# A change to a kernel

A Trainium2 kernel in raw Bass. Each change is traced through the code before it is run; then its result is given, and at the end why.

## The inputs

From the reference program:

~~~python
D_MODEL = 1024
BATCH = 1
SEQ = 512
DEPTH = 2
DEC_BATCH = 8
DEC_SEQ = 1
PAST_LEN = 4096
PAGE_SIZE = 128
N_EVEN = (DEPTH + 1) // 2
N_ODD = DEPTH // 2
EPS = 1e-6
A_HEADS = 4
A_WIDTH = D_MODEL // 2
A_DK = A_WIDTH // A_HEADS
A_DV = A_DK
A_CONV = 4
A_CHUNK = 64
B_HEAD = 64
B_WIDTH = D_MODEL // 2
B_HEADS = B_WIDTH // B_HEAD
B_LORA_W = 64
B_LORA_A = 64
B_LORA_G = 128
B_SHIFT_WIDTH = 3 * B_WIDTH + B_LORA_W + B_LORA_A + B_LORA_G
B_LN_EPS = 64e-5
EVEN_PROJ = 4 * A_WIDTH + 2 * A_HEADS + B_SHIFT_WIDTH
C_DK = 128
C_DV = 128
C_HEADS = D_MODEL // C_DK
C_WIDTH = C_HEADS * C_DK
C_CHUNK = 32
P_HEADS = 8
P_NKEYS = 128
P_NEXPERTS = P_NKEYS * P_NKEYS
P_DKEY = 256
P_TOPK = 16
P_BLOCK = 64
kernel_name = 'hybrid_mlstm_rwkv7_hgrn2_peer_step'
~~~

The reference program's inputs, by name, type and shape:

~~~text
x_prompt: float32 [1, 512, 1024]
x_sample: float32 [8, 1, 1024]
c_prompt: float32 [1, 1024]
c_sample: float32 [8, 1024]
state_mlstm_C: float32 [1, 8, 4, 128, 128]
state_mlstm_n: float32 [1, 8, 4, 128]
state_mlstm_m: float32 [1, 8, 4]
state_mlstm_conv: float32 [1, 8, 3, 1024]
state_rwkv_S: float32 [1, 8, 8, 64, 64]
state_rwkv_shift: float32 [1, 8, 1, 1792]
state_hgrn_S: float32 [1, 8, 8, 128, 128]
norm_mix_g: float32 [2, 1024]
norm_ffn_g: float32 [2, 1024]
norm_final_g: float32 [1024]
ada_w: float32 [2, 1024, 6144]
ada_b: float32 [2, 6144]
even_w_in: float32 [1, 1024, 3848]
even_w_out: float32 [1, 1024, 1024]
mlstm_conv_w: float32 [1, 4, 1024]
mlstm_conv_b: float32 [1, 1024]
mlstm_gate_b: float32 [1, 8]
mlstm_norm_g: float32 [1, 512]
rwkv_mu: float32 [1, 1792]
rwkv_w0: float32 [1, 512]
rwkv_w2: float32 [1, 64, 512]
rwkv_a0: float32 [1, 512]
rwkv_a2: float32 [1, 64, 512]
rwkv_g2: float32 [1, 128, 512]
rwkv_k_k: float32 [1, 512]
rwkv_k_a: float32 [1, 512]
rwkv_r_k: float32 [1, 512]
rwkv_ln_g: float32 [1, 512]
rwkv_ln_b: float32 [1, 512]
odd_w_in: float32 [1, 1024, 4096]
odd_w_out: float32 [1, 1024, 1024]
hgrn_lb_logits: float32 [1, 1024]
hgrn_norm_g: float32 [1, 128]
peer_w_q: float32 [2, 1024, 2048]
peer_keys: float32 [2, 8, 2, 128, 128]
peer_u: float32 [2, 16384, 1024]
peer_v: float32 [2, 16384, 1024]
~~~

## The kernel

This version passes the check below. Parts that the changes do not touch are left out, as marked.

~~~python
from contextlib import ExitStack
import numpy as np
import concourse.bass as bass
from concourse import mybir
from concourse.alu_op_type import AluOpType as ALU
ACT = mybir.ActivationFunctionType
AX = mybir.AxisListType.X
F32 = mybir.dt.float32
F32R = mybir.dt.float32r
U32 = mybir.dt.uint32
P = 128
D = 1024
# ... lines 13 to 26 left out
NK, NH, TOPK = 128, 8, 16
# ... lines 28 to 30 left out
        self.sem = s.ctx.enter_context(s.nc.semaphore(name))
        self.base = 0
    def at(self, n):
        return self.base + n
# ... lines 35 to 49 left out
        for i, (at, size) in enumerate(self.free):
# ... lines 51 to 62 left out
        for at, n in self.free:
# ... lines 64 to 157 left out
        for src, at in pieces:
# ... lines 159 to 175 left out
        at = 0
# ... lines 177 to 208 left out
    def put(name, src, at=0):
# ... lines 210 to 408 left out
def mlstm_gates(s, e):
# ... lines 410 to 412 left out
    with nc.Block() as block:
# ... lines 414 to 448 left out
        def _(sp):
            sp.wait_ge(s.dve_chain.sem, s.dve_chain.base)
            with nc.allow_non_contiguous_dma("a few stabilisers"):
                sp.dma_start(s.out[4].rearrange("o b h -> h (o b)"), e.m_out[:, 0:1]).then_inc(s.stored.sem, 16)
                sp.dma_start(s.out[11].rearrange("o b h -> h (o b)"), e.m_out[:, 1:1 + B]).then_inc(s.stored.sem, 16)
    s.stored.close(32)
    s.step_dve.close(1)
    s.step_act.close(2)
def mlstm_prompt(s, e):
# ... lines 458 to 461 left out
    with nc.Block() as block:
# ... lines 463 to 527 left out
        def _(sp):
            sp.wait_ge(s.step_dve.sem, s.step_dve.at(1 + DVE_STEPS * TT))
            sp.dma_start(s.out[2].rearrange("o b h k v -> k (o b h) v"), e.C[:, 0]).then_inc(s.stored.sem, 16)
            sp.wait_ge(s.stored.sem, s.stored.at(16))
    s.stored.close(16)
# ... lines 533 to 535 left out
def mlstm_samples(s, e):
    nc = s.nc
    ps = s.ps
    with nc.Block() as block:
        @block.sync
        def _(sp):
# ... lines 542 to 545 left out
            for b in range(B):
                sp.dma_start(s.out[9][0, b].rearrange("h k v -> k h v"), e.Cs[:, b * AH:(b + 1) * AH, :]).then_inc(s.stored.sem, 16)
            sp.wait_ge(s.stored.sem, s.stored.at(16 * B))
# ... lines 549 to 604 left out
    s.stored.close(16 * B)
# ... lines 606 to 651 left out
def residual_projection(s, weight, part, kt=DT):
    nc = s.nc
    g = mod_part(s, part)
# ... lines 655 to 799 left out
def rwkv_samples(s, e):
# ... lines 801 to 819 left out
    with nc.Block() as block:
# ... lines 821 to 850 left out
        def _(sp):
            for b in range(B):
                sp.wait_ge(s.step_dve.sem, s.step_dve.at(b + 1))
                dst = s.out[13][0, b].rearrange("(a e) v k -> e v a k", e=2)
                for par in range(2):
                    sp.dma_start(dst[par], e.S[64 * par:64 * par + 64, b]).then_inc(s.stored.sem, 16)
            sp.wait_ge(s.stored.sem, s.stored.at(32 * B))
    s.stored.close(32 * B)
# ... lines 859 to 899 left out
def rwkv_chunks(s, e):
    nc = s.nc
    ps, xb = s.ps, e.xb
    for quad in range(8):
# ... lines 904 to 910 left out
        with nc.Block() as block:
# ... lines 912 to 983 left out
            def _(dve):
# ... lines 985 to 995 left out
                pair = lambda j, par: ps[:, 3 * par + j // 2, (j % 2) * 256:(j % 2) * 256 + 256].rearrange(
                    "p (i t) -> p i t", i=2)
                def masked(dst, j, m):
                    for par in range(2):
                        ins = v.tensor_tensor(dst[:, 2 * par:2 * par + 2, :], pair(j, par),
# ... lines 1001 to 1062 left out
def rwkv_states(s, e):
    nc = s.nc
    ps, xb = s.ps, e.xb
    with nc.Block() as block:
# ... lines 1067 to 1103 left out
        def _(sp):
            sp.wait_ge(s.step_dve.sem, s.step_dve.at(10))
            sp.dma_start(s.out[6][0, 0].rearrange("h v k -> v h k"), e.Zout[:]).then_inc(s.stored.sem, 16)
            sp.wait_ge(s.stored.sem, s.stored.at(16))
    s.stored.close(16)
# ... lines 1109 to 1190 left out
GT = 16
GJ = 8
TJ = 2
NG = NK // GJ
NEG = -3.0e38
QUADS = T // 4
# ... lines 1197 to 1304 left out
def peer_samples(s, q, layer):
# ... lines 1306 to 1311 left out
    with nc.Block() as block:
        @block.sync
        def _(sp):
# ... lines 1315 to 1319 left out
            sp.dma_start(s.pick_dram.rearrange("t (h k) -> t h k", h=NH).rearrange("t h k -> (t h) k"),
                         r.idx[:]).then_inc(s.stored.sem, 16)
            sp.dma_start(s.pgate_dram.rearrange("t (h k) -> t h k", h=NH).rearrange("t h k -> (t h) k"),
                         r.gate[:, 0, :]).then_inc(s.stored.sem, 16)
            sp.wait_ge(s.stored.sem, s.stored.at(32))
# ... lines 1325 to 1347 left out
        def _(act):
# ... lines 1349 to 1351 left out
            nc.scalar.activation(r.hid[:], r.hid[:], ACT.Gelu_apprx_tanh).then_inc(s.step_act.sem, 1)
        @block.tensor
        def _(pe):
            pe.wait_ge(s.step_dve.sem, s.step_dve.at(4))
            for t in range(B):
                pe.wait_ge(q.vs_loaded[t % 2].sem, q.vs_loaded[t % 2].at(16 * (t // 2 + 1)))
                for k in range(DT):
                    ins = nc.tensor.matmul(ps[:, 0, k * B + t:k * B + t + 1], r.vs[:, t % 2, k * P:(k + 1) * P],
                                           r.hid[:, t:t + 1], start=True, stop=True)
                ins.then_inc(s.step_pe.sem, 1)
        @block.vector
        def _(dve):
# ... lines 1364 to 1387 left out
            link(v.tensor_scalar(r.picked[:, 0, :], r.picked[:, 0, :], float(NK), float(layer * NK * NK), ALU.mult, ALU.add))
# ... lines 1389 to 1393 left out
            for t in range(B):
# ... lines 1395 to 1398 left out
                link(v.tensor_reduce(r.hid[:, t:t + 1], r.prod[:], AX, ALU.add))
# ... lines 1400 to 1402 left out
            v.tensor_tensor(r.hid[:], r.hid[:], r.gateT[:], ALU.mult).then_inc(s.step_dve.sem, 1)
# ... lines 1404 to 1408 left out
    s.stored.close(32)
# ... lines 1410 to 1417 left out
def peer_hidden(s, q, layer):
# ... lines 1419 to 1421 left out
    u_dram = s.io["peer_u"][layer].rearrange("(b p a j) (c f) -> a c p b j f", b=4, p=32, j=TJ, c=4)
    eq4 = lambda ap: ap.rearrange("p h (k a) -> p h k a", a=TOPK)
    gbuf = q.gbuf.rearrange("p (o a t j) -> p o a t j", o=2, t=GT, j=GJ)
    exp_unit, pick_unit, quad_unit = {}, {}, {}
    now = [0]
    def routing(dve):
# ... lines 1428 to 1432 left out
                          ps[:, 6, 0:3 * P].rearrange("p (i t) -> p i t", i=3)).then_inc(q.chosen.sem, 1)
            dve.wait_ge(q.chosen.sem, q.chosen.at(t + 1))
        def onehots(t):
            for k in range(t * P // 4, (t + 1) * P // 4):
                if k >= GATE_RING:
                    dve.wait_ge(q.gates_made.sem, q.gates_made.at(k - GATE_RING + 1))
                for i in range(4):
                    at = slice(4 * k + i, 4 * k + i + 1)
                    v.tensor_scalar(q.row1[:, k % GATE_RING, i, :], s.iota[:], q.choice[:, 0, at], q.choice[:, 2, at],
                                    ALU.is_equal, ALU.mult)
                v.tensor_tensor(q.col1[:, k % GATE_RING], s.iota[:].unsqueeze(1).to_broadcast([P, 4, P]),
                                q.choice[:, 1, 4 * k:4 * k + 4].unsqueeze(2).to_broadcast([P, 4, P]),
                                ALU.is_equal).then_inc(q.onehot.sem, 1)
                quad_unit[k] = now[0]
                yield 2.2
        for t in range(TT):
            dve.wait_ge(q.sc_loaded[t % 2].sem, q.sc_loaded[t % 2].at(16 * (t // 2 + 1)))
            yield from top16_rows(s, dve, q.top[:], q.topi, q.scores[:, t % 2], q.work[:], HC)
            four = [P, NH, TOPK, TOPK]
            top = q.top[:].rearrange("p (h c) a -> p c h a", c=2)
            ins = v.tensor_copy(q.topf[:], q.topi)
            ins.then_inc(q.routed.sem, 1)
            dve.wait_ge(q.routed.sem, q.routed.at(t + 1))
            yield 0.4
            link(v.tensor_tensor(eq4(q.cand[:]), top[:, 0].unsqueeze(3).to_broadcast(four),
                                 top[:, 1].unsqueeze(2).to_broadcast(four), ALU.add))
            yield 2.3
            if t:
                settle(t - 1)
                yield 0.6
            yield from top16_rows(s, dve, q.gate[:], q.pos, q.cand[:], q.work[:], NH)
            link(v.tensor_scalar(q.posa, q.pos, 4, None, ALU.logical_shift_right))
            link(v.tensor_scalar(q.pos, q.pos, 15, None, ALU.bitwise_and))
            v.tensor_copy(q.best[:], q.gate[:, :, 0:1])
            v.tensor_copy(q.ab[:, 0], q.posa)
            link(v.tensor_copy(q.ab[:, 1], q.pos))
            v.tensor_tensor(q.gate[:], q.gate[:], q.best[:].to_broadcast([P, NH, TOPK]),
                            ALU.subtract).then_inc(q.shifted.sem, 1)
            exp_unit[t] = now[0]
            yield 1.5
            topf = q.topf[:].rearrange("p (h c) a -> p c h a", c=2)
            for c in range(2):
                link(v.tensor_tensor(q.cand[:].rearrange("p h (k a) -> p (h k) a", a=TOPK),
                                     q.ab[:, c].rearrange("p h k -> p (h k)").unsqueeze(2).to_broadcast([P, HK, TOPK]),
                                     s.iota[:, 0:TOPK].unsqueeze(1).to_broadcast([P, HK, TOPK]), ALU.is_equal))
                yield 2.3
                link(v.tensor_tensor(eq4(q.cand[:]), eq4(q.cand[:]), topf[:, c].unsqueeze(2).to_broadcast(four), ALU.mult))
                yield 2.3
                if c == 0 and t:
                    dve.wait_ge(q.picks_turned.sem, q.picks_turned.at(t))
                link(v.tensor_reduce(q.picked[:, c, :], q.cand[:].rearrange("p h (k a) -> p (h k) a", a=TOPK),
                                     AX, ALU.add))
                yield 2.3
            dve.wait_ge(q.exped.sem, q.exped.at(t + 1))
            link(v.tensor_reduce(q.best[:, :, 0], q.gate[:], AX, ALU.add))
            link(v.reciprocal(q.best[:], q.best[:]))
            v.tensor_tensor(q.picked[:, 2, :].rearrange("p (h k) -> p h k", h=NH), q.gate[:],
                            q.best[:].to_broadcast([P, NH, TOPK]), ALU.mult).then_inc(q.picks.sem, 1)
            pick_unit[t] = now[0]
            yield 1.0
            if t:
                yield from onehots(t - 1)
        settle(TT - 1)
        yield from onehots(TT - 1)
    def turn(dve, n):
        slot, pair = (n // TJ) % 2, n // TJ
        if n % TJ == 0:
            dve.wait_ge(q.u_loaded[slot].sem, q.u_loaded[slot].at(128 * (pair // 2 + 1)))
        if n >= 2:
            dve.wait_ge(q.u_high.sem, q.u_high.at(n - 1))
            dve.wait_ge(q.u_ready.sem, q.u_ready.at(n - 1))
        nc.vector.transpose(q.uT[:, n % 2].rearrange("p k (b e) -> p k b e", b=4),
                            q.u[:, slot, :, n % TJ, :].rearrange("p b (k i) -> p k b i", i=32)).then_inc(q.turned.sem, 1)
    def high_u(act, n):
        act.wait_ge(q.turned.sem, q.turned.at(n + 1))
        if n >= 3:
            act.wait_ge(q.hidden_sum.sem, q.hidden_sum.at(n - 2))
        nc.scalar.copy(q.uTs[:, n % 3, 0], q.uT[:, n % 2]).then_inc(q.u_high.sem, 1)
    def gelu(act, n):
        act.wait_ge(q.hidden_sum.sem, q.hidden_sum.at(n + 1))
# ... lines 1513 to 1520 stand in the diff
        if k % 4 == 0 and group >= 2:
# ... lines 1522 to 1531 stand in the diff
            work = routing(dve)
            credit = 0.0
            for n in range(NK):
                now[0] = n
                turn(dve, n)
                credit += 3.9
                while credit > 0:
                    spent = next(work, None)
                    if spent is None:
                        break
                    credit -= spent
            now[0] = NK
            for _ in work:
                pass
        @block.gpsimd
        def _(pool):
            for n in range(NK):
                pool.wait_ge(q.u_high.sem, q.u_high.at(n + 1))
                nc.gpsimd.tensor_tensor(q.uTs[:, n % 3, 1], q.uT[:, n % 2], f32(q.uTs[:, n % 3, 0]),
                                        ALU.subtract).then_inc(q.u_ready.sem, 1)
        @block.tensor
        def _(pe):
            mm = nc.tensor.matmul
            for n in range(NK + LEAD + 1):
                if n < NK:
                    pe.wait_ge(q.u_ready.sem, q.u_ready.at(n + 1))
                    if n >= 2:
                        pe.wait_ge(q.gelu_ready.sem, q.gelu_ready.at(n - 1))
                    for k in range(DT):
                        for wp, xp in ((0, 0), (0, 1), (1, 0)):
                            ins = mm(ps[:, n % 2, :], q.uTs[:, n % 3, wp, k, :], q.hs[:, xp, k, :],
                                     start=k == 0 and (wp, xp) == (0, 0), stop=k == DT - 1 and wp == 1)
                    ins.then_inc(q.hidden_sum.sem, 1)
                for t in range(TT):
                    if pick_unit[t] == n + LEAD or (n == 0 and pick_unit[t] < LEAD):
                        pe.wait_ge(q.picks.sem, q.picks.at(t + 1))
                        if t:
                            pe.wait_ge(q.chosen.sem, q.chosen.at(t))
                        for i in range(3):
                            ins = nc.tensor.transpose(ps[:, 6, i * P:(i + 1) * P], q.picked[:, i, :], s.ident[:])
                        ins.then_inc(q.picks_turned.sem, 1)
                for k in range(QUADS):
                    if quad_unit[k] == n + LEAD or (n == 0 and quad_unit[k] < LEAD):
                        pe.wait_ge(q.onehot.sem, q.onehot.at(k + 1))
                        if k >= 4:
                            pe.wait_ge(q.gates_copied.sem, q.gates_copied.at(k - 3))
                        for i in range(4):
                            ins = mm(ps[:, 2 + k % 4, i * P:(i + 1) * P], q.row1[:, k % GATE_RING, i, :],
                                     q.col1[:, k % GATE_RING, i, :], start=True, stop=True)
                        ins.then_inc(q.gates_made.sem, 1)
        @block.scalar
        def _(act):
            for n in range(2):
                high_u(act, n)
            for n in range(NK + LEAD + 2):
                if 1 <= n <= NK:
                    gelu(act, n - 1)
                for t in range(TT):
                    if exp_unit[t] == n + 1:
                        act.wait_ge(q.shifted.sem, q.shifted.at(t + 1))
                        nc.scalar.activation(q.gate[:], q.gate[:], ACT.Exp).then_inc(q.exped.sem, 1)
                for k in range(QUADS):
                    if quad_unit[k] == n + 1:
# ... lines 1595 to 1605 stand in the diff
                    for t in ((0, 1), (2, 3))[pair - 1]:
                        if t >= 2:
                            continue
                        sp.dma_start(q.scores[:, t % 2], s.score_dram[t].rearrange("p (a k) -> p a k", a=HC)).then_inc(
                            q.sc_loaded[t % 2].sem, 16)
                if pair >= 2:
                    sp.wait_ge(q.turned.sem, q.turned.at(TJ * (pair - 1)))
                for j in range(TJ):
                    for c in range(4):
                        sp.dma_start(q.u[32 * c:32 * c + 32, slot, :, j, :], u_dram[pair, c][:, :, j]).then_inc(
                            q.u_loaded[slot].sem, 16)
                for t in (2, 3):
                    if pair == (exp_unit[t - 2] + 4) // TJ:
# ... lines 1619 to 1624 stand in the diff
        sem.close(n)
    for i in range(2):
        q.u_loaded[i].close(128 * NK // TJ // 2)
        q.sc_loaded[i].close(16 * TT // 2)
        q.hid_stored[i].close(16 * NK // 2)
        q.gates_stored[i].close(16 * QUADS // 8)
def peer_outputs(s, q, layer):
    nc = s.nc
    ps = s.ps
    f32 = lambda ap: ap.bitcast(F32)
    v_dram = s.io["peer_v"][layer].rearrange("(i a j) d -> a i j d", a=NK // TJ, j=TJ)
    with nc.Block() as block:
        @block.sync
        def _(sp):
            for n in range(NK):
                if n % GJ == 0:
                    part = (n // GJ) % 2
                    if n >= 2 * GJ:
                        sp.wait_ge(q.gated.sem, q.gated.at(n - GJ))
                    sp.dma_start(q.g[:, part], s.gate_dram[n // GJ]).then_inc(q.g_loaded[part].sem, 16)
                if n % TJ == 0:
                    slot = (n // TJ) % 3
                    if n >= 3 * TJ:
                        sp.wait_ge(q.v_ready.sem, q.v_ready.at(n - 2 * TJ))
                    sp.dma_start(q.v[:, slot], v_dram[n // TJ]).then_inc(q.v_loaded[slot].sem, 16)
                if n >= 4:
                    sp.wait_ge(q.gated.sem, q.gated.at(n - 3))
                sp.dma_start(q.hid[:, n % 4], s.hid_dram[n]).then_inc(q.hid_loaded[n % 4].sem, 16)
        @block.scalar
        def _(act):
            for n in range(NK):
                slot = (n // TJ) % 3
                if n % TJ == 0:
                    act.wait_ge(q.v_loaded[slot].sem, q.v_loaded[slot].at(16 * (n // (3 * TJ) + 1)))
                if n >= 3:
                    act.wait_ge(q.out_sum.sem, q.out_sum.at(n - 2))
                nc.scalar.copy(q.vs[:, n % 3, 0], q.v[:, slot, n % TJ, :]).then_inc(q.v_high.sem, 1)
                act.wait_ge(q.gated.sem, q.gated.at(n + 1))
                nc.scalar.copy(q.ws[:, n % 3, 0], q.w[:, n % 2]).then_inc(q.w_high.sem, 1)
        @block.gpsimd
        def _(pool):
            for n in range(NK):
                slot = (n // TJ) % 3
                pool.wait_ge(q.v_high.sem, q.v_high.at(n + 1))
                nc.gpsimd.tensor_tensor(q.vs[:, n % 3, 1], q.v[:, slot, n % TJ, :], f32(q.vs[:, n % 3, 0]),
                                        ALU.subtract).then_inc(q.v_ready.sem, 1)
        @block.vector
        def _(dve):
            for n in range(NK):
                part = (n // GJ) % 2
                dve.wait_ge(q.hid_loaded[n % 4].sem, q.hid_loaded[n % 4].at(16 * (n // 4 + 1)))
                if n % GJ == 0:
                    dve.wait_ge(q.g_loaded[part].sem, q.g_loaded[part].at(16 * (n // (2 * GJ) + 1)))
                if n >= 2:
                    dve.wait_ge(q.w_ready.sem, q.w_ready.at(n - 1))
                nc.vector.tensor_tensor(q.w[:, n % 2], q.hid[:, n % 4], q.g[:, part, :, n % GJ], ALU.mult).then_inc(q.gated.sem, 1)
                dve.wait_ge(q.w_high.sem, q.w_high.at(n + 1))
                nc.vector.tensor_tensor(q.ws[:, n % 3, 1], q.w[:, n % 2], f32(q.ws[:, n % 3, 0]),
                                        ALU.subtract).then_inc(q.w_ready.sem, 1)
            gate = mod_part(s, 5)
            dve.wait_ge(q.out_sum.sem, q.out_sum.at(NK))
            for k in range(DT):
                nc.vector.scalar_tensor_tensor(s.x[:, k, 0:T], ps[:, k, :], gate[:, k, 0:1], s.x[:, k, 0:T],
                                               ALU.mult, ALU.add)
        @block.tensor
        def _(pe):
            for n in range(NK):
                pe.wait_ge(q.v_ready.sem, q.v_ready.at(n + 1))
                pe.wait_ge(q.w_ready.sem, q.w_ready.at(n + 1))
                for o in range(DT):
                    for vp, wp in ((0, 0), (0, 1), (1, 0)):
                        ins = nc.tensor.matmul(ps[:, o, :], q.vs[:, n % 3, vp, o * P:(o + 1) * P], q.ws[:, n % 3, wp],
                                               start=n == 0 and (vp, wp) == (0, 0), stop=n == NK - 1 and vp == 1)
                ins.then_inc(q.out_sum.sem, 1)
    for sem in (q.v_high, q.v_ready, q.gated, q.w_high, q.w_ready, q.out_sum):
        sem.close(NK)
    for i in range(2):
        q.g_loaded[i].close(16 * NK // GJ // 2)
    for i in range(3):
        q.v_loaded[i].close(16 * len(range(i, NK // TJ, 3)))
    for i in range(4):
        q.hid_loaded[i].close(16 * NK // 4)
def peer(s, layer):
    q = s.peer
    s.close_arena()
    with ExitStack() as own:
# ... lines 1711 to 1721 left out
        with ExitStack() as second:
# ... lines 1723 to 1734 left out
            r.prod, r.hid = whole("s_prod", [P, D]), whole("s_hid", [P, B])
            peer_samples(s, q, layer)
        with ExitStack() as second:
            whole = lambda name, shape: s.sb(f"{name}{layer}", shape, second)
            q.uTs = s.sb(f"u_parts{layer}", [P, 3, 2, DT, P], second, F32R)
            q.u, q.uT, q.hid = whole("u_rows", [P, 2, 4, TJ, 256]), whole("u_turned", [P, 2, DT, P]), whole("hidden", [P, 2, T])
# ... lines 1741 to 1748 left out
            q.gbuf = s.h[:].rearrange("p a b -> p (a b)")[:, 0:2 * NG * GT * GJ]
            peer_hidden(s, q, layer)
    with ExitStack() as own:
        whole = lambda name, shape: s.sb(f"{name}{layer}", shape, own)
        q.vs, q.ws = s.sb(f"v_parts{layer}", [P, 3, 2, D], own, F32R), s.sb(f"w_parts{layer}", [P, 3, 2, T], own, F32R)
        q.v, q.g, q.hid, q.w = (whole("v_rows", [P, 3, TJ, D]), whole("gates", [P, 2, T, GJ]), whole("hidden_in", [P, 4, T]),
# ... lines 1755 to 1816 left out
def hgrn_samples(s, o):
    nc = s.nc
    ps = s.ps
    with nc.Block() as block:
        @block.sync
        def _(sp):
            for b in range(B):
                sp.dma_start(o.S8[:, b], s.io["state_hgrn_S"][0, b].rearrange("h k v -> k h v")).then_inc(s.loaded.sem, 16)
            for b in range(B):
                sp.wait_ge(s.step_dve.sem, s.step_dve.at(2 * b + 2))
                sp.dma_start(s.out[15][0, b].rearrange("h k v -> k h v"), o.S8[:, b]).then_inc(s.stored.sem, 16)
            sp.wait_ge(s.stored.sem, s.stored.at(16 * B))
# ... lines 1829 to 1859 left out
    s.stored.close(16 * B)
# ... lines 1861 to 1876 left out
def hgrn_prompt(s, o):
# ... lines 1878 to 1986 left out
    with nc.Block() as block:
        @block.sync
        def _(sp):
            sp.dma_start(s.out[8][0, 0].rearrange("h k v -> k h v"), o.S[:]).then_inc(s.stored.sem, 16)
            sp.wait_ge(s.stored.sem, s.stored.at(16))
    s.stored.close(16)
# ... lines 1993 to 2019 left out
def final_output(s, f):
# ... lines 2021 to 2032 left out
    with nc.Block() as block:
        @block.sync
        def _(sp):
            for t in range(TT):
                sp.dma_start(s.out[0][0, t * P:(t + 1) * P, :], f.y[:, t, :]).then_inc(s.stored.sem, 16)
            sp.dma_start(s.out[1].rearrange("b t d -> (b t) d"), f.y[0:B, TT, :]).then_inc(s.stored.sem, 16)
            sp.wait_ge(s.stored.sem, s.stored.at(16 * (TT + 1)))
    s.stored.close(16 * (TT + 1))
# ... lines 2041 to 2052 left out
def rows_out(s, e, src, stores):
# ... lines 2054 to 2058 left out
    with nc.Block() as block:
        @block.sync
        def _(sp):
            for i, (_, n, dst) in enumerate(stores):
                sp.dma_start(dst, e.rows_out[0:n, i, :]).then_inc(s.stored.sem, 16)
            sp.wait_ge(s.stored.sem, s.stored.at(16 * len(stores)))
    s.stored.close(16 * len(stores))
# ... lines 2066 to 2098 left out
def build(nc, io, out):
    with ExitStack() as ctx:
# ... lines 2101 to 2110 left out
        s.stored = Signal(s, "stored")
# ... lines 2112 to 2143 left out
        s.gate_dram = nc.dram_tensor("gate_matrices", [NG, P, T, GJ], F32).ap()
        s.hid_dram = nc.dram_tensor("hidden_tiles", [NK, P, T], F32).ap()
# ... lines 2146 to 2168 left out
        q.gelu_ready = Signal(s, "gelu_ready")
        q.gates_copied = Signal(s, "gates_copied")
# ... lines 2171 to 2181 left out
        q.hid_stored = [Signal(s, f"hid_stored{i}") for i in range(2)]
        q.gates_stored = [Signal(s, f"gates_stored{i}") for i in range(2)]
# ... lines 2184 to 2217 left out
~~~

## The check

Each version is built for the chip and then run in the instruction-level simulator with its race detector on. The run must end, and the outputs must be finite and agree with the reference within bounds. A version can fail by a data race, a semaphore race, a deadlock, NaN or inf, wrong values, a read of memory that it has not written, or a refusal by the build. The simulator fills memory that was never written with NaN and refuses most reads of bytes that still belong to an earlier tile.

## Change 1, to the kernel above

~~~diff
--- before.py
+++ after.py
@@ -1513,8 +1513,6 @@
         if n >= 2:
             act.wait_ge(q.hid_stored[n % 2].sem, q.hid_stored[n % 2].at(16 * (n // 2)))
         nc.scalar.activation(q.hid[:, n % 2, :], ps[:, n % 2, :], ACT.Gelu_apprx_tanh).then_inc(q.gelu_ready.sem, 1)
-        act.wait_ge(q.gelu_ready.sem, q.gelu_ready.at(n + 1))
-        act.dma_start(s.hid_dram[n], q.hid[:, n % 2, :]).then_inc(q.hid_stored[n % 2].sem, 16)
     def gates_out(act, k):
         group, part = k // 4, (k // 4) % 2
         act.wait_ge(q.gates_made.sem, q.gates_made.at(k + 1))
@@ -1522,10 +1520,6 @@
             act.wait_ge(q.gates_stored[part].sem, q.gates_stored[part].at(16 * (group // 2)))
         nc.scalar.copy(gbuf[:, part].rearrange("p a t j -> p t a j")[:, 4 * (k % 4):4 * (k % 4) + 4],
                        ps[:, 2 + k % 4, :].rearrange("p (t a j) -> p t a j", t=4, j=GJ)).then_inc(q.gates_copied.sem, 1)
-        if k % 4 == 3:
-            act.wait_ge(q.gates_copied.sem, q.gates_copied.at(k + 1))
-            act.dma_start(s.gate_dram.rearrange("a i (g t) j -> g i a (t j)", t=GT)[group],
-                          gbuf[:, part].rearrange("p a t j -> p a (t j)")).then_inc(q.gates_stored[part].sem, 16)
     with nc.Block() as block:
         @block.vector
         def _(dve):
@@ -1595,11 +1589,17 @@
                         gates_out(act, k)
                 if n + 2 < NK:
                     high_u(act, n + 2)
-            for i in range(2):
-                act.wait_ge(q.hid_stored[i].sem, q.hid_stored[i].at(16 * NK // 2))
-                act.wait_ge(q.gates_stored[i].sem, q.gates_stored[i].at(16 * QUADS // 8))
         @block.sync
         def _(sp):
+            def store_hidden(n):
+                sp.wait_ge(q.gelu_ready.sem, q.gelu_ready.at(n + 1))
+                sp.dma_start(s.hid_dram[n], q.hid[:, n % 2, :]).then_inc(q.hid_stored[n % 2].sem, 16)
+            def store_gates(group):
+                sp.wait_ge(q.gates_copied.sem, q.gates_copied.at(4 * group + 4))
+                sp.dma_start(s.gate_dram.rearrange("a i (g t) j -> g i a (t j)", t=GT)[group],
+                             gbuf[:, group % 2].rearrange("p a t j -> p a (t j)")).then_inc(
+                                 q.gates_stored[group % 2].sem, 16)
+            stored, grouped = 0, 0
             for pair in range(NK // TJ):
                 slot = pair % 2
                 if pair in (1, 2):
@@ -1619,6 +1619,22 @@
                         sp.wait_ge(q.routed.sem, q.routed.at(t - 1))
                         sp.dma_start(q.scores[:, t % 2], s.score_dram[t].rearrange("p (a k) -> p a k", a=HC)).then_inc(
                             q.sc_loaded[t % 2].sem, 16)
+                while stored <= TJ * pair - 5:
+                    store_hidden(stored)
+                    stored += 1
+                while grouped < QUADS // 4 and quad_unit[4 * grouped + 3] <= TJ * pair - 3:
+                    store_gates(grouped)
+                    grouped += 1
+            while stored < NK or grouped < QUADS // 4:
+                if grouped < QUADS // 4 and (stored == NK or quad_unit[4 * grouped + 3] <= stored):
+                    store_gates(grouped)
+                    grouped += 1
+                else:
+                    store_hidden(stored)
+                    stored += 1
+            for i in range(2):
+                sp.wait_ge(q.hid_stored[i].sem, q.hid_stored[i].at(16 * NK // 2))
+                sp.wait_ge(q.gates_stored[i].sem, q.gates_stored[i].at(16 * QUADS // 8))
     for sem, n in ((q.turned, NK), (q.u_high, NK), (q.u_ready, NK), (q.hidden_sum, NK), (q.gelu_ready, NK),
                    (q.onehot, QUADS), (q.gates_made, QUADS), (q.gates_copied, QUADS), (q.picks, TT), (q.picks_turned, TT),
                    (q.chosen, TT), (q.shifted, TT), (q.exped, TT), (q.routed, TT)):
~~~

### Trace

1. Hunks in order.
 - `gelu` loses its self-wait on `gelu_ready` and its ACT store `q.hid[:, n % 2, :]` → `s.hid_dram[n]` (incrementing `hid_stored[n % 2]`).
 - `gates_out` loses its self-wait on `gates_copied` and its ACT store of `gbuf[:, part]` → `s.gate_dram` (incrementing `gates_stored[part]`).
 - The scalar program loses the final waits on `hid_stored` and `gates_stored`. The sync program gains `store_hidden`, `store_gates` and two counters.
 - The sync pair loop gains two inner loops; after it come a drain loop and the moved final waits. No tile, bank or shape changes.

2. Names and counts. `NK=128` and `TJ=2` give 64 pairs; the indexing of the two-deep `hid` gives 64 stores per slot, and `16*NK//2` = 1024 = 64·16. T is 512 by `SEQ`, so `QUADS` = 128, giving 32 groups, 16 per part; `16*QUADS//8` = 256 = 16·16. `quad_unit` is filled while the vector body is traced; `@block.vector` precedes `@block.sync`, and the tensor and scalar bodies already read it. Source and destination patterns equal those removed. SP and ACT are both HWDGE issuers per the Trainium skill, and neither source is PSUM.

3. Is `q.hid` read before it is written? `store_hidden(n)` waits `gelu_ready >= n+1`, incremented by the activation itself. ACT is strict FIFO per the Trainium skill, so n+1 increments mean gelu n completed. Is the slot overwritten too early? `gelu(n)` waits `hid_stored[n%2] >= 16*(n//2)`: gelu 2 waits for 16 (store 0), gelu 3 for 16 on the other semaphore, gelu 64 for 512 (stores 0..62), gelu 127 for 1008 (63 stores). Store n is issued only after gelu n, which itself waited for store n-2, so a slot never has two DMAs sharing its semaphore. That meets the skill's warning about partial increments.

4. `gbuf`. `store_gates(g)` waits `gates_copied >= 4g+4`, so all four copies of that group are complete. Group g's first copy waits `gates_stored[part] >= 16*(g//2)`: g=2 waits 16, g=31 waits 240. Each part again has at most one DMA in flight. This closes on the retained wait under `if k % 4 == 0 and group >= 2`.

5. Did the removed ACT self-waits order anything else? `uTs` reuse is guarded by `hidden_sum` in `high_u`; `uT` reuse by `u_high` and `u_ready` in `turn`; PSUM banks 0 and 1 by PE's `gelu_ready` wait; banks 2 to 5 by `gates_copied.at(k - 3)`. All remain. The final drain now stands on SP within the same block, so the stores have landed before the block ends and `peer_outputs` reads DRAM.

6. The real question is a cycle: SP is one in-order instruction stream, and it now blocks on ACT before issuing later u loads. At pair p it waits `turned >= 2p-2`, loads units 2p and 2p+1, then stores hidden up to 2p-5 and groups whose last quad unit is ≤ 2p-3. First trips: p=1, 2 store no hidden tile; p=3 stores hidden 0 and 1; p=63 ends at 121.

7. Can hidden store 2p-5 need an unloaded u? `gelu(2p-5)` is in ACT trip 2p-4 and needs PE unit 2p-5. ACT has done `high_u` only up to 2p-3, which is loaded. PE earlier waited in trip 2p-6 on DVE unit 2p-6+LEAD. Units through 2p+1 are loaded, so LEAD up to 7 is safe. LEAD's value is left out, but the passing waits bound it where PE waits on that unit: `turn(m)` needs u_high of unit m-2, which needs hidden_sum of unit m-5, so PE waiting at n on unit n+LEAD needs LEAD ≤ 5. Closed.

8. Can ACT wait on a store that SP has not reached? `gelu(2p-3)` needs store 2p-5, issued in pair p after `turn(2p-3)`. That turn needs u_high of unit 2p-5, made in ACT trip 2p-7 after gelu 2p-8, which needs store 2p-10, issued in pair p-2. Middle trip p=32: store 59 follows turn 61, which needs high 59, gelu 56 and store 54; store 54 belongs to pair 30. No cycle.

9. Exp, where DVE waits on ACT. For exp unit e, ACT is in trip e-1 after gelu e-2, which needs store e-4. That is issued at p = ceil((e+1)/2), needing `turned` of e-1 or e, so at most turn(e-1), already passed by DVE in unit e. The score load waits `routed`, which precedes the exp in the same row, while its pair, (e+4)//2, is later. Closed.

10. Gate ring. Let q be the unit of quad 4g-5 (last of group g-2) and Q that of quad 4g. ACT trip Q-1 waits for store g-2. With credit 3.9 and cost 2.2, at most two quads share a unit inside the main loop, so six consecutive quads give Q ≥ q+2. SP reaches store g-2 at p = ceil((q+3)/2), needing at most turn(q+1) and gelu q-1. ACT blocked at Q-1 has done gelu Q-2 ≥ q, and DVE's gates_made waits before that turn concern earlier quads. Closed inside the loop.

11. The tail. After pair 63, `stored` = 122 and groups through unit 123 are out. A group with q=127 goes after hidden 126, whose gelu opens ACT trip 127, so that is safe. Quads left to `now[0] = NK` all have unit 128, with no two-per-unit limit. ACT copies them in trip 127, before gelu 127 in trip 128. A group with q=128 satisfies neither `stored == NK` nor `quad_unit <= stored` until hidden 127 is stored.

12. When would that close a cycle? Some group g must start with unit 128 while group g-2 also ends at 128. The latest pair is g=31 with quad 119, so quads 119..127, nine quads or 19.8 of work, must be left after unit 127. If fewer remain, ACT finishes trip 127 and gelu 127 follows.

13. Is so much left? The loop spends about 128·3.9 = 499.2. Printed yields are about 90 per row (70.4 one-hots, 19.6 others), near 360 in total. `top16_rows` is left out; its two calls would need about 40 per row for the cycle, against about 35 to fit. The constant 3.9 looks set to exhaust the work near the last unit, but the printed lines do not prove it. No failure is shown.

14. Weighing. Data ordering and semaphore counts close firmly. The riskiest new access is SP's store of `q.hid`, closed by `gelu_ready.at(n + 1)` and the retained `hid_stored` wait. The remaining risk is a tail deadlock if nine or more quads spill past the last unit. The forecast is a pass, with deadlock the main alternative.

Verdict before the run: it passes the check (chance of passing: 80 in 100).

### Result

The version passed the check. It also gave the right result on a Trainium2 chip.

## Why change 1 passed

A near version deadlocked:

~~~text
DeadlockException: Deadlock detected!
simulate(): machine quiescent with 15 timeline(s) still parked — deadlock:
  Core 0: ACT waits for SP, SP waits for ACT.
  Core 0: ACT is stuck at I-13561 (TensorCopy, kernel.py:1521): gates_stored0 (Sem156) is 208 and must be >= 224. SP I-14508 (DMACopy, kernel.py:1599) would add 16, but comes 1 instruction after I-14506, where SP is stuck; 18 more inst
~~~

From that version to this one:

~~~diff
--- before.py
+++ after.py
@@ -1623,5 +1623,5 @@
                     store_hidden(stored)
                     stored += 1
-                while quad_unit[4 * grouped + 3] <= TJ * pair - 5:
+                while grouped < QUADS // 4 and quad_unit[4 * grouped + 3] <= TJ * pair - 3:
                     store_gates(grouped)
                     grouped += 1
~~~

The riskiest point is SP's single in-order stream: each store now sits behind earlier stores that wait on ACT. Call q the unit of a group's last quad and Q the unit where the group two later starts. ACT reaches that later group's first copy in trip Q-1, having issued gelus only through Q-2. With 3.9 credit and 2.2 per quad, the loop allows Q = q+2.

`quad_unit[4 * grouped + 3] <= TJ * pair - 3` issues the group's store after hidden stores no later than q-1 (even q) or q-2 (odd q), whose gelus ACT has already done. With `- 5`, the hidden stores ahead run to q+1 for even q. ACT would then need the gate store before gelu q+1, while SP waits for gelu q+1 before the gate store.

The message fits. 208 is thirteen stores on part 0, and 224 belongs to group 28, which needs group 26's store. That DMA stands one instruction behind SP's block. ACT at group 28 has already copied group 26, so SP likely waits in `store_hidden` on `gelu_ready`; the message does not name that wait. The rule is the code's program order on two in-order queues. The added bound `grouped < QUADS // 4` guards the index and is not what the message shows.

The trace in hindsight. The forecast was right. Step 10 decided it: Q ≥ q+2 against a gate store that needs at most gelu q-1, exactly the margin the near version loses. Recounted: 64 pairs, 1024 and 256 final counts, 122 hidden stores after the pair loop, 499.2 credit, and nine quads making 19.8. Step 7 worked around the left-out LEAD by a bound. Step 13 rested on the left-out `top16_rows`; the pass settles that doubt, since the tail cycle of steps 11 and 12 did not arise. The chip result agrees with the ordering argued in steps 3 to 5.

To carry over. When stores move from the producing engine to another engine's in-order queue, check for each store which waits stand ahead of it there, and whether the producer can satisfy all of them before it blocks on that store's completion.
